# A change to a kernel

A Trainium2 kernel in raw Bass. Each change is traced through the code before it is run; then its result is given, and at the end why.

## The inputs

From the reference program:

~~~python
D_MODEL = 1024
BATCH = 1
SEQ = 512
DEPTH = 2
GRID_W = 64
CTX_LEN = 256
F32 = jnp.float32
EPS = 1e-6
NEG = -1e30
N_MOD = 9
FFN_RESIDUAL = 0.5
D_FF = 256 * math.ceil(8 * D_MODEL / 3 / 256)
HEAD_DIM = 64
A_Q_HEADS = D_MODEL // (2 * HEAD_DIM)
A_KV_HEADS = max(1, A_Q_HEADS // 4)
WINDOW = 128
BLOCK = 128
ROPE_BASE = 10000.0
R_DIM = 64
R_HEADS = D_MODEL // (2 * R_DIM)
R_CHUNK = 128
R_MIN_EXP = 5.0
A_Q_W = A_Q_HEADS * HEAD_DIM
A_KV_W = A_KV_HEADS * HEAD_DIM
R_W = R_HEADS * R_DIM
Q_WIDTHS = (A_Q_W, R_W, R_W)
KV_WIDTHS = (A_KV_W, A_KV_W, R_W, R_W)
Q_SIDE = sum(Q_WIDTHS)
IN_W = Q_SIDE + sum(KV_WIDTHS)
MIX_W = A_Q_W + R_W
HY_EMB = 33
HY_ORDER = 64
HY_SHORT = 3
HY_MAX_DECAY = math.log(1e-2) / 0.3
HY_MIN_DECAY = math.log(1e-2) / 1.5
N_EVEN = (DEPTH + 1) // 2
N_ODD = DEPTH // 2
kernel_name = 'hybrid_swa_retention_hyena_prefix_dit'
_drawn_inputs = setup_inputs
def setup_inputs(seed: int = 0) -> dict:
    key = jax.random.key(seed)
    ks = iter(jax.random.split(key, 32))
    D = D_MODEL
    def nrm(shape, s):
        return jax.random.normal(next(ks), shape, F32) * s
    expo = jnp.arange(R_HEADS, dtype=F32) + R_MIN_EXP
    decay0 = jnp.log(2.0 ** expo - 1.0)
    return {
        'x': nrm((BATCH, SEQ, D), 1.0),
        'c': nrm((BATCH, D), 1.0),
        'ctx': nrm((BATCH, CTX_LEN, D), 1.0),
        'c_ctx': nrm((D,), 1.0),
        'w_mod': nrm((DEPTH, D, N_MOD * D), 0.5 * D ** -0.5),
        'b_mod': nrm((DEPTH, N_MOD * D), 0.02),
        'norm_pre': 1.0 + nrm((DEPTH, 3, D), 0.02),
        'norm_post': 1.0 + nrm((DEPTH, 3, D), 0.02),
        'ffn_gate': nrm((DEPTH, 2, D, D_FF), D ** -0.5),
        'ffn_up': nrm((DEPTH, 2, D, D_FF), D ** -0.5),
        'ffn_down': nrm((DEPTH, 2, D_FF, D), D_FF ** -0.5),
        'mix_w_in': nrm((N_EVEN, D, IN_W), D ** -0.5),
        'attn_sink': nrm((N_EVEN, A_Q_HEADS), 0.5),
        'ret_decay': decay0 + nrm((N_EVEN, 2, R_HEADS), 0.1),
        'mix_w_out': nrm((N_EVEN, MIX_W, D), MIX_W ** -0.5),
        'hy_w_in': nrm((N_ODD, D, 3 * D), D ** -0.5),
        'hy_b_in': nrm((N_ODD, 3 * D), 0.02),
        'hy_short_w': nrm((N_ODD, HY_SHORT, 3 * D), HY_SHORT ** -0.5),
        'hy_short_b': nrm((N_ODD, 3 * D), 0.02),
        'hy_f0': nrm((N_ODD, HY_EMB, HY_ORDER), HY_EMB ** -0.5),
        'hy_fb0': nrm((N_ODD, HY_ORDER), 0.1),
        'hy_f1': nrm((N_ODD, HY_ORDER, HY_ORDER), HY_ORDER ** -0.5),
        'hy_fb1': nrm((N_ODD, HY_ORDER), 0.1),
        'hy_f2': nrm((N_ODD, HY_ORDER, HY_ORDER), HY_ORDER ** -0.5),
        'hy_fb2': nrm((N_ODD, HY_ORDER), 0.1),
        'hy_f3': nrm((N_ODD, HY_ORDER, 2 * D), 0.05 * HY_ORDER ** -0.5),
        'hy_freq': 1.0 + nrm((N_ODD, HY_ORDER), 0.02),
        'hy_bias': nrm((N_ODD, D), 1.0),
        'hy_w_out': nrm((N_ODD, D, D), D ** -0.5),
    }
def setup_inputs(seed=0):
    import zlib
    import numpy as np
    out = dict(_drawn_inputs(seed))
    spreads = {}
    factors = {'norm_pre': 3.172,
     'norm_post': 5.307,
     'attn_sink': 64.0,
     'hy_b_in': 6.024,
     'hy_short_b': 5.597,
     'hy_fb0': 4.56,
     'hy_fb1': 4.791,
     'hy_fb2': 2.941,
     'hy_freq': 8.0}
    for name, (base, spread) in spreads.items():
        noise = np.random.default_rng([zlib.crc32(name.encode()), seed]).standard_normal(out[name].shape)
        drawn = base * np.exp(spread * noise) if base else spread * noise
        out[name] = jnp.asarray(drawn.astype(out[name].dtype))
    for name, factor in factors.items():
        out[name] = (out[name] * factor).astype(out[name].dtype)
    return out
~~~

## The kernel

This version passes the check below. Parts that the changes do not touch are left out, as marked.

~~~python
from contextlib import ExitStack
import math
import numpy as np
import concourse.bass as bass
from concourse import mybir
F32 = mybir.dt.float32
F32R = mybir.dt.float32r
ALU = mybir.AluOpType
ACT = mybir.ActivationFunctionType
AX = mybir.AxisListType
P = 128
D = 1024
KT = D // P
SEQ = 512
CTX = 256
ALL = SEQ + CTX
# ... lines 17 to 19 left out
HEAD = 64
HEADS = 8
EPS = 1e-6
NEG = -1e30
QK_SCALE = HEAD ** -0.5
RING = 4
# ... lines 26 to 28 left out
G_LOW = -2 * P
G_W = 11 * P
HB = 256
POS_TILES = 8
HID = 64
# ... lines 34 to 36 left out
NMOD = 9
SHIFT, SCALE, GATE = range(3)
AK, AV, AQ, RV, RK, RQ, RG = [12], [13], [0, 1, 2, 3], [18, 19, 20, 21], [14, 15, 16, 17], [4, 5, 6, 7], [8, 9, 10, 11]
ORDER = RG[:1] + RQ + RG[1:] + RK + RV + AV + AK + AQ
WITH_CTX = AK + AV + RV + RK
ROTATED = [t for t in ORDER if t in AK + AQ + RK + RQ]
VALUES = RV + AV
# ... lines 44 to 65 stand in the diff
    body(0, False)
    if unrolled:
        for i in range(1, n - 1):
            body(i, False)
    elif n > 2:
# ... lines 71 to 78 left out
def build(nc, io):
# ... lines 80 to 108 left out
        return next(s.cols for _, s in stages if s.first <= b < s.first + s.blocks)
    with ExitStack() as ctx:
        def sb(name, shape, dt=F32):
            return ctx.enter_context(nc.sbuf_tensor(name, shape, dt))
        def sem(name):
            return ctx.enter_context(nc.semaphore(name))
        with ExitStack() as r:
            taper = r.enter_context(nc.sbuf_tensor("taper", [P, 4, 2, 512], F32))
            pos = r.enter_context(nc.sbuf_tensor("pos", [P, 512], F32))
            hid_w = r.enter_context(nc.sbuf_tensor("hid_w", [P, 3, P], F32))
            hid = r.enter_context(nc.sbuf_tensor("hid", [P, 512], F32))
            hid_arg_t = r.enter_context(nc.sbuf_tensor("hid_arg_t", [P, 512], F32))
            turns = r.enter_context(nc.sbuf_tensor("turns", [P, 512], F32))
        with ExitStack() as r:
            h_hi = r.enter_context(nc.sbuf_tensor("h_hi", [P, KT, SEQ], F32R))
            h_lo = r.enter_context(nc.sbuf_tensor("h_lo", [P, KT, SEQ], F32R))
        filt = sb("filt", [P, 3, 4, 512])
# ... lines 126 to 133 stand in the diff
        b_mod = sb("b_mod", [P, 2, NMOD, KT])
        g_pre = sb("g_pre", [P, 2, 3, KT])
        g_post = sb("g_post", [P, 2, 3, KT])
        c_cols = sb("c_cols", [P, KT, 2])
        c_silu = sb("c_silu", [P, KT, 32])
        ident = sb("ident", [P, P])
        ones = sb("ones", [P, P])
        eps = sb("eps", [P, 1])
        prod = sb("prod", [P, 2, SEQ])
        square = sb("square", [P, 2, SEQ])
        sumsq = sb("sumsq", [P, SEQ])
        rms = sb("rms", [P, 4])
        rinv = sb("rinv", [P, 4])
        full = sb("full", [P, 2, SEQ])
# ... lines 148 to 150 left out
        head_ones = sb("head_ones", [P, P])
        fb = sb("fb", [P, 4])
        sink = sb("sink", [P, HEADS])
        ret = sb("ret", [P, 2 * HEADS])
        log_decay = sb("log_decay", [P, 2 * HEADS])
        ls = sb("ls", [P, 6, 2 * HEADS])
        stats = sb("stats", [P, 2, 8])
# ... lines 158 to 164 left out
        def rb(name, shape, dt=F32):
            return scopes[-1].enter_context(nc.sbuf_tensor(name, shape, dt))
        with region():
# ... lines 168 to 171 left out
            silu = square
# ... lines 173 to 175 left out
        with region():
            rv = rb("rv", [P, ALL // P, 512])
            rk = rb("rk", [P, 4, ALL])
# ... lines 179 to 186 stand in the diff
                hc_lo = rb("hc_lo", [P, KT, CTX], F32R)
                rope = rb("rope", [P, 2, SEQ])
                rg = rb("rg", [P, 4, SEQ])
            with region():
# ... lines 191 to 200 stand in the diff
            made = rb("made", [P, 3, 4, 512])
            taps1 = rb("taps1", [P, POS_TILES, 512])
            f3 = rb("f3", [P, D])
# ... lines 204 to 220 left out
        psum = ctx.enter_context(nc.psum_tensor("psum", [P, 8, 512], F32))
        DOWN_BANK, STAT, RBC, MODP, MODT = (4, 3), 4, 5, 6, 7
# ... lines 223 to 228 left out
        mod_used, mod_row_ready, mod_turned, mod_ready = map(
            sem, ("mod_used", "mod_row_ready", "mod_turned", "mod_ready"))
# ... lines 231 to 239 left out
        side_loaded, padded, dve_step = sem("side_loaded"), sem("padded"), sem("dve_step")
# ... lines 241 to 243 left out
        probs_turned, probs_t_ready, pv_done = map(sem, ("probs_turned", "probs_t_ready", "pv_done"))
        att_hi_ready, att_out_ready, ret_hi_ready, ret_out_ready = map(
            sem, ("att_hi_ready", "att_out_ready", "ret_hi_ready", "ret_out_ready"))
        ls_in, ls_exp = sem("ls_in"), sem("ls_exp")
# ... lines 248 to 254 stand in the diff
        taper_landed = [sem(f"taper_landed{i}") for i in range(4)]
        part_sum, odd_ready, filt_ready = map(sem, ("part_sum", "odd_ready", "filt_ready"))
        odd_part = raw[:, 2:4, :].rearrange("p b (a c) -> p (b a) c", c=512)
# ... lines 258 to 262 left out
        osq_ready, osum_ready, orms_ready, oval_ready = map(sem, ("osq_ready", "osum_ready", "orms_ready", "oval_ready"))
        def products(eng, step_sem, step, c, i, part, t0, t1, done, before):
            def flat(v):
# ... lines 266 to 277 left out
            def make(n):
                nonlocal step
                eng.tensor_tensor(terms[n], pairs[n][0], pairs[n][1], ALU.mult).then_inc(step_sem, 1)
                step += 1
                made[n] = step
            def add(n, last=False):
# ... lines 284 to 300 left out
        def _(sp):
# ... lines 302 to 306 left out
            for q in range(PAIRS):
                if q >= 4:
                    sp.wait_ge(taps_ready, 2 * (q - 3))
                sp.dma_start(taper[:, q % 4], io["decay"][q]).then_inc(taper_landed[q % 4], 16)
# ... lines 311 to 357 left out
        def _(pe):
# ... lines 359 to 599 left out
                        norm_spread(CTX, CTX_RBC, ctx_wide)
                after(ORDER[-1])
            def attention_retention():
# ... lines 603 to 609 stand in the diff
                    q = aq[:, h // 2, n * P:n * P + P]
                    if u >= 2:
                        pe.wait_ge(probs_t_ready, u - 1)
                    a = 2 * (u % 2)
                    pe.matmul(psum[:, a, 0:(hi - lo) * P], q, k[:, lo * P:hi * P], start=True, stop=True)
                    pe.matmul(psum[:, a + 1, 0:CTX], q, k[:, SEQ:ALL], start=True, stop=True).then_inc(scores_ready, 1)
                def turn(u):
                    a, w = 2 * (u % 2), window(u)[4] // P
                    pe.wait_ge(probs_ready, u + 1)
                    for t in range(w):
# ... lines 620 to 672 stand in the diff
                    pe.wait_ge(lo_split, RING + b + 1)
                    pe.wait_ge(result_read, at["p"] + 1)
                    for k in range(KT):
# ... lines 676 to 683 left out
            project(mix_out, lambda k: pe.wait_ge(att_out_ready, k + 1) if k < 4 else pe.wait_ge(ret_out_ready, k - 3))
# ... lines 685 to 687 left out
            def hyena():
                norm(SEQ, KT)
                at["h"] += KT
                def turn(d):
                    pe.wait_ge(u_t_ready, d + 1)
                    if d >= 2:
                        pe.wait_ge(u_ready, d - 1)
                    for t in range(4):
                        ins = pe.transpose(psum[:, 6 + d % 2, t * P:t * P + P], u_t[:, d, t * P:t * P + P], ident[:, :])
                    ins.then_inc(u_turned, 1)
# ... lines 698 to 740 left out
        def _(act):
            at = {"p": 0, "f": 0, "norm": 0, "xr": 0, "pre": 0, "stat": 0}
            def split_hi(b0, i, cols):
# ... lines 744 to 746 left out
                act.activation(w_hi[:, slot, 0:cols], raw[:, slot, 0:cols], ACT.Copy).then_inc(hi_split, 1)
# ... lines 748 to 755 left out
            def copy_odd(n):
# ... lines 757 to 759 left out
                act.activation(odd_part[:, n % 4, :], psum[:, 2 * (n % 2) + 1, :], ACT.Copy).then_inc(odd_ready, 1)
            def gate_up(s, T, beside=lambda i, j: None):
                b0, p0, f0 = s.first, at["p"], at["f"]
                def step(i, last):
                    for j in range(2):
                        ahead(s, i, 2 * j + 2, last)
                        ahead(s, i, 2 * j + 3, last)
                        bank = (p0 + 2 * j) % 4
                        act.wait_ge(block_done, RING + b0 + 4 * i + 2 * j + 1)
                        act.activation(silu[:, j, 0:T], psum[:, bank, 0:T], ACT.Silu).then_inc(silu_ready, 1)
                        act.wait_ge(result_read, BANKS + p0 + 4 * i + 2 * j + 2)
                        act.activation(act_hi[:, bass.ds(2 * i + j, 1), 0:T], prod[:, j:j + 1, 0:T],
                                       ACT.Copy).then_inc(act_hi_ready, 1)
# ... lines 773 to 802 left out
            def norm(T, added=False, bank=STAT):
# ... lines 804 to 809 left out
                act.activation(rms[:, 0:T // P], psum[:, bank, 0:T // P], ACT.Sqrt, bias=eps[:, 0:1],
                               scale=1.0 / D).then_inc(rms_ready, 1)
# ... lines 812 to 817 left out
            def adaln_tile(T, layer, i, who, hi, d):
# ... lines 819 to 822 left out
                act.activation(full[:, d % 2, 0:T], prod[:, d % 2, 0:T], ACT.Identity,
                               bias=mod[:, layer, 3 * i, who, d:d + 1],
                               scale=gain_in[:, layer, i, who, d:d + 1]).then_inc(full_ready, 1)
# ... lines 826 to 866 left out
            for dst, src in ((ident, "ident"), (b_mod, "b_mod"), (g_pre, "g_pre"), (g_post, "g_post"), (rot, "rot"),
                             (head_ones, "head_ones"), (sink, "sink"), (ret, "ret")):
                act.dma_start(dst[:], io[src]).then_inc(loaded, 16)
# ... lines 870 to 898 left out
            def mixer_in():
# ... lines 900 to 906 left out
                def ctx_in(tiles):
                    for d in tiles:
                        act.wait_ge(norm_ready, c0 + d + 1)
                        act.activation(y[:, d, CTX:SEQ], y[:, d, 0:CTX], ACT.Identity, bias=mod[:, 0, 3, 1, d:d + 1],
                                       scale=gain_in[:, 0, 1, 1, d:d + 1]).then_inc(full_ready, 1)
                        act.wait_ge(full_ready, c0 + d + 1)
                        act.activation(hc_hi[:, d, :], y[:, d, CTX:SEQ], ACT.Copy).then_inc(h_hi_ready, 1)
# ... lines 914 to 922 left out
                def turned():
                    nonlocal values
                    act.wait_ge(v_turned, values + 1)
                    dst = rv[:, :, values * P:values * P + P] if values < len(RV) else av
                    act.activation(dst[:, 0:4, :], psum[:, 6, :].rearrange("p (t c) -> p t c", t=4), ACT.Copy)
                    act.activation(dst[:, 4:6, :], psum[:, 7, 0:CTX].rearrange("p (t c) -> p t c", t=2),
                                   ACT.Copy).then_inc(v_ready, 1)
                    values += 1
                for n, tile in enumerate(ORDER):
                    b = mix_in.first + n
                    split_ahead(b)
                    if tile == RV[1]:
                        act.wait_ge(ls_in, 1)
                        act.activation(ls[:, 1, :], ls[:, 0, :], ACT.Exp, scale=-1.0).then_inc(ls_exp, 1)
                    if n and ORDER[n - 1] in VALUES:
                        turned()
                    if tile in ROTATED:
# ... lines 940 to 942 left out
                        act.activation(full[:, rotated % 2, :], psum[:, p % 4, :], ACT.Copy).then_inc(z_copied, 1)
# ... lines 944 to 952 left out
            def attention_retention():
                def exps(u):
                    w, i = window(u)[4], u % 2
# ... lines 956 to 962 stand in the diff
                    act.wait_ge(rsum_ready, u + 1)
                    act.activation(probs[:, i, 0:w], probs[:, i, 0:w], ACT.Copy, scale=stats[:, i, 5:6]).then_inc(probs_ready, 1)
# ... lines 965 to 994 stand in the diff
                    act.activation(h_hi[:, 4 + t, :], full[:, 0, :], ACT.Copy).then_inc(ret_hi_ready, 1)
# ... lines 996 to 1004 stand in the diff
                        normalize(s - 1)
                    if s < UNITS:
                        exps(s)
# ... lines 1008 to 1017 stand in the diff
                n0, p0 = KT * at["norm"], at["p"]
                warm_root()
                for d in range(KT):
# ... lines 1021 to 1023 left out
                    act.activation(square[:, d % 2, :], y[:, d, :], ACT.Square).then_inc(square_ready, 1)
# ... lines 1025 to 1031 left out
            ffn(ffns[2], SEQ, 0, 2, 0, x, True)
            ffn(ffns[3], SEQ, 1, 0, 0, x, True)
            def hyena():
# ... lines 1035 to 1041 stand in the diff
                                   ACT.Copy).then_inc(u_ready, 1)
                for n in range(24):
                    b = hy_in.first + n
                    if n < 22:
                        split_ahead(b)
                    d, kind = divmod(n, 3)
# ... lines 1048 to 1051 left out
                    act.activation(zp[:, n % 2, 1:SEQ + 1], psum[:, at["p"] % 4, :], ACT.Identity,
                                   bias=hy_cols[:, 0, col:col + 1]).then_inc(z_ready, 1)
# ... lines 1054 to 1057 left out
                    dst = x0[:, d, :] if kind == 2 else short[:, kind, :]
                    act.activation(dst, zp[:, n % 2, 1:SEQ + 1], ACT.Identity, bias=hy_cols[:, 4, col:col + 1],
                                   scale=hy_cols[:, 2, col:col + 1]).then_inc(mid_ready, 1)
# ... lines 1061 to 1063 left out
                for c in range(2):
                    if c:
                        act.wait_ge(lo_split, RING + hy_out.first)
                    for k in range(8):
                        act.wait_ge(uf_sum, 8 * c + k + 1)
                        act.activation(u_f[c][:, k // 4, k % 4, :], psum[:, k % 4, :], ACT.Copy).then_inc(uf_ready, 1)
                for d in range(KT):
# ... lines 1071 to 1076 left out
                    act.activation(h_hi[:, d, :], u_t[:, d, :], ACT.Copy).then_inc(g_hi_ready, 1)
# ... lines 1078 to 1084 left out
        def _(dve):
            at = {"p": 0, "f": 0, "norm": 0, "xr": 0, "pre": 0, "group": 0, "step": 0, "z": 3}
            dve.memset(ones[:, :], 1.0).then_inc(zeroed, 1)
            dve.memset(eps[:, :], EPS).then_inc(zeroed, 1)
# ... lines 1089 to 1102 left out
            def mod_copy(g):
                dve.wait_ge(mod_used, RING + 8 * g + 8)
                dve.tensor_copy(mod_row[:, :], psum[:, MODP, 0:256]).then_inc(mod_row_ready, 1)
            def mod_finish(g, layer, v):
                dve.wait_ge(mod_turned, g + 1)
                turned = psum[:, MODT, 0:256].rearrange("p (h j c) -> p c j h", h=2, j=4)
                for who in range(2):
                    dst = mod[:, layer, bass.ds(v, 1), who, :].rearrange("p o (j h) -> p (o j) h", h=2)
                    bias = b_mod[:, layer, bass.ds(v, 1), :].rearrange("p o (j h) -> p (o j) h", h=2)
                    ins = dve.tensor_tensor(dst, turned[:, who], bias, ALU.add)
                ins.then_inc(mod_ready, 1)
            def make_taps(some):
                for n in some:
                    q, half = divmod(n, 2)
# ... lines 1117 to 1119 left out
                    dve.tensor_tensor(taps[c][:, 4 * half + t, :], psum[:, 2 * (q % 2) + half, :], taper[:, q % 4, half, :],
                                      ALU.mult).then_inc(taps_ready, 1)
# ... lines 1122 to 1162 left out
            def gate_up(s, T, beside=lambda i, j: None):
                b0, p0, f0, g0 = s.first, at["p"], at["f"], at["group"]
                def step(i, last):
                    for j in range(2):
# ... lines 1167 to 1170 left out
                        bank = (p0 + 2 * j + 1) % 4
# ... lines 1172 to 1345 left out
            def seq(ins):
                ins.then_inc(dve_step, 1)
                at["step"] += 1
                dve.wait_ge(dve_step, at["step"])
# ... lines 1350 to 1403 left out
            def mixer_in():
# ... lines 1405 to 1414 left out
                def ctx_in(tiles):
                    for d in tiles:
                        dve.tensor_tensor(y[:, d, 0:CTX], cx[:, d, :], psum[:, CTX_RBC, 0:CTX], ALU.mult).then_inc(norm_ready, 1)
# ... lines 1418 to 1422 left out
                def beside(n):
# ... lines 1424 to 1430 left out
                    elif n == 6:
                        dve.wait_ge(rbc_ready, at["norm"])
                        ctx_in(range(KT))
                    elif n == 7:
                        ctx_in_lo(range(KT))
                def rotate(bank, tile):
                    nonlocal rotated
# ... lines 1438 to 1457 stand in the diff
                                src, dst = slice(HEAD * g, HEAD * g + HEAD), slice(HEAD * half, HEAD * half + HEAD)
                                ins = dve.tensor_tensor(ak[dst, 2 * g + half, 0:SEQ], prod[src, r, :], square[src, r, :], ALU.add)
                    ins.then_inc(roped, 1)
                    rotated += 1
                for n, tile in enumerate(ORDER):
# ... lines 1463 to 1467 left out
                    bank = at["p"] % 4
                    if tile in VALUES:
# ... lines 1470 to 1472 left out
                        dve.tensor_copy(sumsq[:, :], psum[:, bank, :]).then_inc(result_read, 1)
                        dve.tensor_copy(prod[:, 1, 0:CTX], psum[:, (bank + 1) % 4, 0:CTX]).then_inc(result_read, 1)
# ... lines 1475 to 1478 left out
                    elif tile in RG:
                        ins = dve.tensor_copy(rg[:, tile - RG[0], :], psum[:, bank, :])
                        ins.then_inc(result_read, 1)
                        at["p"] += 1
                    elif tile in WITH_CTX:
                        ctx_bank = (bank + 1) % 4
# ... lines 1485 to 1491 stand in the diff
                                    ins = dve.tensor_copy(ak[dst, 2 * g + half, SEQ:ALL], psum[src, ctx_bank, 0:CTX])
                            seq(ins)
                        rotate(bank, tile)
                        dve.sem_inc(result_read, 1)
                        at["p"] += 1
                    else:
                        rotate(bank, tile)
# ... lines 1499 to 1503 left out
            def attention_retention():
                dve.wait_ge(side_loaded, 32)
                def take(u):
                    h, n, lo, hi, w = window(u)
# ... lines 1508 to 1514 left out
                    dve.tensor_scalar(stats[:, i, 1:2], stats[:, i, 0:1], sink[:, h:h + 1], -1.0, ALU.max,
                                      ALU.mult).then_inc(scores_read, 1)
                def normalize(u):
                    w, i = window(u)[4], u % 2
                    dve.wait_ge(exp_ready, u + 1)
                    seq(dve.tensor_tensor(stats[:, i, 4:5], stats[:, i, 2:3], stats[:, i, 3:4], ALU.add))
                    dve.reciprocal(stats[:, i, 5:6], stats[:, i, 4:5]).then_inc(rsum_ready, 1)
                def att_out(t):
                    dve.wait_ge(att_hi_ready, t + 1)
# ... lines 1524 to 1547 stand in the diff
                    dve.reciprocal(full[:, 0, part], full[:, 1, part]).then_inc(dve_step, 1)
                    at["step"] += 1
                def finish(t):
                    dve.wait_ge(dve_step, at["step"])
                    seq(dve.tensor_tensor(prod[:, 0, :], prod[:, 0, :], full[:, 0, :], ALU.mult))
                    dve.tensor_tensor(full[:, 0, :], prod[:, 0, :], silu_g[:, t, :], ALU.mult).then_inc(oval_ready, 1)
                def ret_out(t):
                    dve.wait_ge(ret_hi_ready, t + 1)
                    dve.tensor_tensor(h_lo[:, 4 + t, :], full[:, 0, :], h_hi[:, 4 + t, :].bitcast(F32),
# ... lines 1557 to 1562 stand in the diff
                    if 1 <= s <= UNITS:
                        normalize(s - 1)
                    if s < UNITS:
                        take(s)
                    if s - INVERTED - 3 in PAIR_END:
                        ret_out(PAIR_END.index(s - INVERTED - 3))
                    for i in items_of(s):
                        if i < ITEMS:
# ... lines 1571 to 1576 left out
            def project(s):
                n0, b0 = KT * at["norm"], s.first
                seq(dve.memset(sumsq[:, :], 0.0))
                for d in range(KT):
# ... lines 1581 to 1588 left out
                    dve.tensor_tensor(sumsq[:, :], sumsq[:, :], square[:, d % 2, :], ALU.add).then_inc(square_used, 1)
# ... lines 1590 to 1601 left out
            def hyena():
# ... lines 1603 to 1607 left out
                for n in range(24):
# ... lines 1609 to 1613 left out
                    dst = x0[:, d, :] if kind == 2 else short[:, kind, :]
                    dve.wait_ge(mid_ready, n + 1)
                    dve.scalar_tensor_tensor(dst, zp[:, n % 2, 0:SEQ], hy_cols[:, 1, col:col + 1], dst, ALU.mult, ALU.add).then_inc(result_read, 1)
                    at["p"] += 1
                    dve.wait_ge(result_read, BANKS + at["p"])
                    dve.scalar_tensor_tensor(dst, zp[:, n % 2, 2:SEQ + 2], hy_cols[:, 3, col:col + 1], dst, ALU.mult, ALU.add).then_inc(conv_done, 1)
                    if kind == 1:
                        dve.wait_ge(conv_done, n + 1)
                        dve.tensor_tensor(u_t[:, d, :], short[:, 0, :], short[:, 1, :], ALU.mult).then_inc(u_t_ready, 1)
                def gate(n):
# ... lines 1624 to 1628 left out
                    dve.tensor_tensor(u_t[:, n, :], square[:, n % 2, :], x0[:, n, :], ALU.mult).then_inc(g_ready, 1)
# ... lines 1630 to 1651 left out
        def _(pool):
            def load_mods(layer):
                with pool.Fori(0, NMOD) as v:
                    for k in range(KT):
# ... lines 1656 to 1663 stand in the diff
            pool.wait_ge(roped, len(RQ) + len(RK))
            pool.dma_start(rope[:], io["rope"][:, 0:2]).then_inc(rope_landed, 16)
# ... lines 1666 to 1680 stand in the diff
            pool.wait_ge(block_done, RING + hy_in.first)
            pool.wait_ge(x_ready, 40)
            pool.dma_start(hy_cols[:, 0, :], io["hy_b_in"]).then_inc(side_loaded, 16)
# ... lines 1684 to 1686 left out
            pool.memset(zp[:], 0.0).then_inc(padded, 1)
# ... lines 1688 to 1699 left out
def constants():
    t = {}
    t["ident"] = np.eye(P, dtype=np.float32)
    half = HEAD // 2
# ... lines 1704 to 1726 left out
    dist = np.arange(G_W)[None] + G_LOW - 3 * P - np.arange(P)[:, None]
# ... lines 1728 to 1743 left out
    for half in range(2):
        t["pos"][HID * half:HID * half + EMB] = emb[:, order[half]]
    lo, hi = math.log(1e-2) / 1.5, math.log(1e-2) / 0.3
    deltas = np.abs(np.linspace(lo, hi, D, dtype=np.float32))
    decay = np.exp(-tt[:, None] * deltas[None]).astype(np.float32)[order].reshape(2, 4, P, 2, 512)
# ... lines 1749 to 1753 left out
    fwd = np.concatenate([np.cos(n * th), -np.sin(n * th)], 1)
# ... lines 1755 to 1798 left out
    for half in range(2):
# ... lines 1800 to 1818 left out
~~~

## The check

Each version is built for the chip and then run in the instruction-level simulator with its race detector on. The run must end, and the outputs must be finite and agree with the reference within bounds. A version can fail by a data race, a semaphore race, a deadlock, NaN or inf, wrong values, a read of memory that it has not written, or a refusal by the build. The simulator fills memory that was never written with NaN and refuses most reads of bytes that still belong to an earlier tile.

## Change 1, to the kernel above

~~~diff
--- before.py
+++ after.py
@@ -44,22 +44,21 @@
 FIRST_CTX = ORDER.index(RK[0])
 KEY_TILES = ALL // P
 UNITS = HEADS * (SEQ // P)
-ITEMS = HEADS * KEY_TILES
+ITEMS = HEADS // 2 * KEY_TILES
 ZERO = 3 * P - G_LOW
-LAG = 2
-PAIR_ITEMS = 2 * KEY_TILES
+LAG = 1
+ITEM_STEPS = UNITS - 4
 def items_of(s):
-    return range(min(ITEMS + LAG, ITEMS * s // UNITS), min(ITEMS + LAG, ITEMS * (s + 1) // UNITS))
+    return range(min(ITEMS + LAG, ITEMS * s // ITEM_STEPS), min(ITEMS + LAG, ITEMS * (s + 1) // ITEM_STEPS))
 def step_of(item):
     return next(s for s in range(2 * UNITS) if item in items_of(s))
-PAIR_END = [step_of(PAIR_ITEMS * (t + 1) - 1 + LAG) for t in range(HEADS // 2)]
-TABLE_AT = [step_of(KEY_TILES * h + 3) for h in range(HEADS)]
+PAIR_END = [step_of(KEY_TILES * (t + 1) - 1 + LAG) for t in range(HEADS // 2)]
+TABLE_AT = [step_of(KEY_TILES * t + 4) for t in range(HEADS // 2)]
 INVERTED = 3
 MIX_STEPS = PAIR_END[-1] + INVERTED + 4
-def sums_before(s):
-    return sum(end + 1 < s for end in PAIR_END)
 def window(u):
-    h, n = divmod(u, SEQ // P)
+    t, n, a = u // 8, u // 2 % 4, u % 2
+    h = 2 * t + a
     lo, hi = max(n - 1, 0), min(n + 2, SEQ // P)
     return h, n, lo, hi, (hi - lo) * P + CTX
 def stepped(eng, n, body, unrolled=False):
@@ -126,8 +125,13 @@
         term = sb("term", [P, 2, 1024])
         x = sb("x", [P, KT, SEQ])
         raw = sb("raw", [P, RING, 1024])
-        w_hi = sb("w_hi", [P, RING, 1024], F32R)
-        w_lo = sb("w_lo", [P, RING, 1024], F32R)
+        with ExitStack() as r:
+            w_hi = r.enter_context(nc.sbuf_tensor("w_hi", [P, RING, 1024], F32R))
+        spare_hi = sb("spare_hi", [P, RING, 1024])
+        with ExitStack() as r:
+            w_lo = r.enter_context(nc.sbuf_tensor("w_lo", [P, RING, 1024], F32R))
+        spare_lo = sb("spare_lo", [P, RING, 1024])
+        idle_hi, idle_lo = (v[:, 0:2, :].rearrange("p b c -> p (b c)") for v in (spare_hi, spare_lo))
         mod = sb("mod", [P, 2, NMOD, 2, KT])
         gain_in = sb("gain_in", [P, 2, 3, 2, KT])
         gain_out = sb("gain_out", [P, 2, 3, 2, KT])
@@ -179,8 +183,8 @@
             aq = rb("aq", [P, 4, SEQ])
             ak = rb("ak", [P, 4, ALL])
             with region():
-                rb("inner", [P, 28 * 256])
-                rq = rb("rq", [P, HEADS, SEQ])
+                rb("inner", [P, 32 * 256])
+                rq = rb("rq", [P, 4, SEQ])
                 av = rb("av", [P, ALL // P, P])
             with region():
                 hc_hi = rb("hc_hi", [P, KT, CTX], F32R)
@@ -191,10 +195,10 @@
                 mask = rb("mask", [P, MASK_W])
                 dist = rb("dist", [P, G_W])
                 probs = rb("probs", [P, 2, 640])
-                probs_t = rb("probs_t", [P, 2, 640])
-                corner = rb("corner", [P, P])
-                decay = rb("decay", [P, G_W])
-                decay_ctx = rb("decay_ctx", [P, 2, SEQ])
+                probs_t = rb("probs_t", [P, 4, 640])
+                corner = rb("corner", [P, 2, P])
+                decay_ctx = rb("decay_ctx", [P, 2, 2, SEQ])
+                decay = [idle_hi[:, 0:G_W], idle_lo[:, 0:G_W]]
         with region():
             rb("kept", [P, KT, CTX])
             taps0 = rb("taps0", [P, POS_TILES, 512])
@@ -248,7 +252,7 @@
         arg_ready, decay_exp = sem("arg_ready"), sem("decay_exp")
         ret_scores, att_ready, ret_done = sem("ret_scores"), sem("att_ready"), sem("ret_done")
         table_ready, rsum_ready = sem("table_ready"), sem("rsum_ready")
-        weighed = [square[:, 0, :], square[:, 1, :], sumsq[:, :]]
+        weighed = [square[:, 0, :], square[:, 1, :], sumsq[:, :], idle_hi[:, G_W:G_W + SEQ]]
         silu_g = term[:].rearrange("p a (b c) -> p (a b) c", c=SEQ)
         hid_landed, hid_sum, hid_arg, hid_ready = map(sem, ("hid_landed", "hid_sum", "hid_arg", "hid_ready"))
         f3_landed, dft_landed, taps_sum, taps_ready = map(sem, ("f3_landed", "dft_landed", "taps_sum", "taps_ready"))
@@ -603,7 +607,6 @@
                 pe.wait_ge(roped, len(ROTATED))
                 pe.wait_ge(v_ready, len(VALUES))
                 pe.wait_ge(result_read, at["p"] + BANKS)
-                ring = []
                 def score(u):
                     h, n, lo, hi, _ = window(u)
                     k = ak[:, 2 * (h // 4) + h % 2, :]
@@ -620,53 +623,54 @@
                         ins = pe.transpose(psum[:, a + t // 4, t % 4 * P:t % 4 * P + P], probs[:, u % 2, t * P:t * P + P],
                                            ident[:, :])
                     ins.then_inc(probs_turned, 1)
-                def pv(u):
-                    h, n, lo, hi, _ = window(u)
+                def pv(p):
+                    h, n, lo, hi, _ = window(2 * p)
                     keys = list(range(lo, hi)) + [4, 5]
-                    r0 = HEAD * (h % 2)
-                    pe.wait_ge(probs_t_ready, u + 1)
-                    if u % 8 == 0 and u:
-                        pe.wait_ge(att_out_ready, u // 8)
+                    g = HEAD * (h // 4)
+                    pe.wait_ge(probs_t_ready, 2 * p + 2)
+                    if p % 4 == 0 and p:
+                        pe.wait_ge(att_out_ready, p // 4)
                     for t, key in enumerate(keys):
-                        ins = pe.matmul(psum[r0:r0 + HEAD, 4, n * P:n * P + P],
-                                        av[:, key, HEAD * (h // 4):HEAD * (h // 4) + HEAD], probs_t[:, u % 2, t * P:t * P + P],
-                                        start=(t == 0), stop=(t == len(keys) - 1))
-                    ins.then_inc(pv_done, 1)
-                def ring_bank():
-                    if len(ring) >= 2:
-                        pe.wait_ge(*ring[-2])
-                    return 5 + len(ring) % 2
+                        for a in range(2):
+                            ins = pe.matmul(psum[HEAD * a:HEAD * a + HEAD, 4, n * P:n * P + P], av[:, key, g:g + HEAD],
+                                            probs_t[:, (2 * p + a) % 4, t * P:t * P + P],
+                                            start=(t == 0), stop=(t == len(keys) - 1))
+                            if t == len(keys) - 1:
+                                ins.then_inc(pv_done, 1)
                 def ret_score(i):
-                    h, j = divmod(i, KEY_TILES)
-                    pe.matmul(psum[:, ring_bank(), :], rk[:, h // 2, j * P:j * P + P], rq[:, h, :],
-                              start=True, stop=True).then_inc(ret_scores, 1)
-                    ring.append((att_ready, i + 1))
+                    t, j = divmod(i, KEY_TILES)
+                    pe.wait_ge(att_ready, 2 * i)
+                    for a in range(2):
+                        rows = slice(HEAD * a, HEAD * a + HEAD)
+                        pe.matmul(psum[:, 5 + a, :], rk[rows, t, j * P:j * P + P], rq[rows, t, :],
+                                  start=True, stop=True).then_inc(ret_scores, 1)
                 def ret_value(i):
-                    h, j = divmod(i, KEY_TILES)
-                    r0 = HEAD * (h % 2)
-                    pe.wait_ge(att_ready, i + 1)
-                    if i and i % PAIR_ITEMS == 0:
-                        pe.wait_ge(osq_ready, i // PAIR_ITEMS)
-                    pe.matmul(psum[r0:r0 + HEAD, 7, :], rv[:, j, h * HEAD:h * HEAD + HEAD], weighed[i % 3],
-                              start=(j == 0), stop=(j == KEY_TILES - 1)).then_inc(ret_done, 1)
+                    t, j = divmod(i, KEY_TILES)
+                    pe.wait_ge(att_ready, 2 * i + 2)
+                    if t and j == 0:
+                        pe.wait_ge(orms_ready, t)
+                    for a in range(2):
+                        h = 2 * t + a
+                        pe.matmul(psum[HEAD * a:HEAD * a + HEAD, 7, :], rv[:, j, h * HEAD:h * HEAD + HEAD],
+                                  weighed[2 * (i % 2) + a], start=(j == 0), stop=(j == KEY_TILES - 1)).then_inc(ret_done, 1)
                 def sums(t):
                     pe.wait_ge(osq_ready, t + 1)
-                    pe.matmul(psum[:, ring_bank(), :], head_ones[:, :], full[:, 0, :], start=True, stop=True).then_inc(osum_ready, 1)
-                    ring.append((orms_ready, t + 1))
+                    pe.matmul(psum[:, 7, :], head_ones[:, :], full[:, 0, :], start=True, stop=True).then_inc(osum_ready, 1)
                 for s in range(MIX_STEPS):
                     if s < UNITS:
                         score(s)
+                    if s - 1 in PAIR_END:
+                        sums(PAIR_END.index(s - 1))
                     for i in items_of(s):
                         if i < ITEMS:
                             ret_score(i)
+                    if 1 <= s <= UNITS:
+                        turn(s - 1)
+                    if s % 2 and 3 <= s <= UNITS + 1:
+                        pv((s - 3) // 2)
+                    for i in items_of(s):
                         if i >= LAG:
                             ret_value(i - LAG)
-                    if 1 <= s <= UNITS:
-                        turn(s - 1)
-                    if 2 <= s <= UNITS + 1:
-                        pv(s - 2)
-                    if s - 1 in PAIR_END:
-                        sums(PAIR_END.index(s - 1))
             def project(s, ready):
                 for d in range(s.blocks):
                     b = s.first + d
@@ -956,7 +960,7 @@
                     act.wait_ge(scores_read, u + 1)
                     act.activation(probs[:, i, 0:w], probs[:, i, 0:w], ACT.Exp, bias=stats[:, i, 1:2],
                                    accum_out=stats[:, i, 2:3])
-                    act.activation(stats[:, i, 3:4], sink[:, u // 4:u // 4 + 1], ACT.Exp,
+                    act.activation(stats[:, i, 3:4], sink[:, window(u)[0]:window(u)[0] + 1], ACT.Exp,
                                    bias=stats[:, i, 1:2]).then_inc(exp_ready, 1)
                 def normalize(u):
                     w, i = window(u)[4], u % 2
@@ -965,30 +969,32 @@
                 def copy_out(u):
                     a, w = 2 * (u % 2), window(u)[4]
                     act.wait_ge(probs_turned, u + 1)
-                    if u >= 2:
-                        act.wait_ge(pv_done, u - 1)
+                    if u >= 4:
+                        act.wait_ge(pv_done, 2 * (u // 2 - 1))
                     flat = psum[:, a:a + 2, :].rearrange("p b c -> p (b c)")
-                    act.activation(probs_t[:, u % 2, 0:w], flat[:, 0:w], ACT.Copy).then_inc(probs_t_ready, 1)
+                    act.activation(probs_t[:, u % 4, 0:w], flat[:, 0:w], ACT.Copy).then_inc(probs_t_ready, 1)
                 def att_out(t):
                     act.wait_ge(pv_done, 8 * t + 8)
                     act.activation(h_hi[:, t, :], psum[:, 4, :], ACT.Copy).then_inc(att_hi_ready, 1)
                 def table(h):
+                    t, a = divmod(h, 2)
                     act.wait_ge(arg_ready, h + 1)
-                    if h:
-                        act.wait_ge(att_ready, KEY_TILES * (h - 1) + 4)
-                        act.wait_ge(table_ready, 2 * h)
-                    act.activation(decay[:, 0:ZERO], dist[:, 0:ZERO], ACT.Exp, scale=log_decay[:, HEADS + h:HEADS + h + 1])
-                    act.activation(decay[:, ZERO + P:G_W], dist[:, ZERO + P:G_W], ACT.Exp, scale=log_decay[:, h:h + 1])
-                    act.activation(decay[:, ZERO:ZERO + P], corner[:, :], ACT.Exp).then_inc(decay_exp, 1)
+                    if t:
+                        act.wait_ge(att_ready, 2 * KEY_TILES * (t - 1) + 8)
+                        act.wait_ge(table_ready, 4 * t)
+                    d = decay[a]
+                    act.activation(d[:, 0:ZERO], dist[:, 0:ZERO], ACT.Exp, scale=log_decay[:, HEADS + h:HEADS + h + 1])
+                    act.activation(d[:, ZERO + P:G_W], dist[:, ZERO + P:G_W], ACT.Exp, scale=log_decay[:, h:h + 1])
+                    act.activation(d[:, ZERO:ZERO + P], corner[:, a, :], ACT.Exp).then_inc(decay_exp, 1)
                 def squares(t):
-                    act.wait_ge(ret_done, PAIR_ITEMS * (t + 1))
+                    act.wait_ge(ret_done, 2 * KEY_TILES * (t + 1))
                     if t:
                         act.wait_ge(ret_out_ready, t)
                     act.activation(prod[:, 0, :], psum[:, 7, :], ACT.Copy)
                     act.activation(full[:, 0, :], psum[:, 7, :], ACT.Square).then_inc(osq_ready, 1)
-                def root(t, bank):
+                def root(t):
                     act.wait_ge(osum_ready, t + 1)
-                    act.activation(full[:, 1, :], psum[:, bank, :], ACT.Sqrt, bias=eps[:, 0:1],
+                    act.activation(full[:, 1, :], psum[:, 7, :], ACT.Sqrt, bias=eps[:, 0:1],
                                    scale=1.0 / HEAD).then_inc(orms_ready, 1)
                 def ret_out(t):
                     act.wait_ge(oval_ready, t + 1)
@@ -996,9 +1002,10 @@
                 act.wait_ge(side_loaded, 32)
                 act.wait_ge(gate_ready, 2)
                 table(0)
+                table(1)
                 for s in range(MIX_STEPS):
-                    if s in PAIR_END:
-                        squares(PAIR_END.index(s))
+                    if s - 1 in PAIR_END:
+                        root(PAIR_END.index(s - 1))
                     if s >= 10 and (s - 10) % 8 == 0 and s <= UNITS + 2:
                         att_out((s - 10) // 8)
                     if 1 <= s <= UNITS:
@@ -1008,10 +1015,10 @@
                     if 1 <= s <= UNITS:
                         copy_out(s - 1)
                     if s in TABLE_AT[:-1]:
-                        table(TABLE_AT.index(s) + 1)
-                    if s - 1 in PAIR_END:
-                        t = PAIR_END.index(s - 1)
-                        root(t, 5 + (min(ITEMS, items_of(s).stop) + t) % 2)
+                        for a in range(2):
+                            table(2 * TABLE_AT.index(s) + 2 + a)
+                    if s in PAIR_END:
+                        squares(PAIR_END.index(s))
                     if s - INVERTED - 2 in PAIR_END:
                         ret_out(PAIR_END.index(s - INVERTED - 2))
             def project(s):
@@ -1035,7 +1042,7 @@
                 norm(SEQ)
                 adaln_in(SEQ, 1, 1, 0, h_hi)
                 act.wait_ge(side_loaded, 16 * 6)
-                act.wait_ge(padded, 3)
+                act.wait_ge(padded, 2)
                 def turned(d):
                     act.wait_ge(u_turned, d + 1)
                     act.activation(u[:, :, d * P:d * P + P], psum[:, 6 + d % 2, :].rearrange("p (t c) -> p t c", t=4),
@@ -1438,20 +1445,15 @@
                     r = rotated % 2
                     if tile in RQ[:1] + AK:
                         dve.wait_ge(rope_landed, 16 if tile == RQ[0] else 32)
-                    if tile == RQ[0]:
-                        dve.wait_ge(padded, 1)
                     dve.wait_ge(rot_ready, rotated + 1)
                     dve.tensor_tensor(prod[:, r, :], psum[:, bank, :], rope[:, 0, :], ALU.mult).then_inc(result_read, 1)
                     seq(dve.tensor_tensor(square[:, r, :], psum[:, 4 + r, :], rope[:, 1, :], ALU.mult))
                     at["p"] += 1
                     dve.wait_ge(result_read, BANKS + at["p"])
-                    if tile in AQ or tile in RK:
-                        dst = aq[:, tile, :] if tile in AQ else rk[:, tile - RK[0], 0:SEQ]
+                    if tile not in AK:
+                        dst = (aq[:, tile, :] if tile in AQ else rk[:, tile - RK[0], 0:SEQ] if tile in RK else
+                               rq[:, tile - RQ[0], :])
                         ins = dve.tensor_tensor(dst, prod[:, r, :], square[:, r, :], ALU.add)
-                    elif tile in RQ:
-                        for half in range(2):
-                            rows = slice(HEAD * half, HEAD * half + HEAD)
-                            ins = dve.tensor_tensor(rq[rows, 2 * (tile - RQ[0]) + half, :], prod[rows, r, :], square[rows, r, :], ALU.add)
                     else:
                         for g in range(2):
                             for half in range(2):
@@ -1485,7 +1487,7 @@
                         if tile in RK:
                             seq(dve.tensor_copy(rk[:, tile - RK[0], SEQ:ALL], psum[:, ctx_bank, 0:CTX]))
                         else:
-                            dve.wait_ge(padded, 2)
+                            dve.wait_ge(padded, 1)
                             for g in range(2):
                                 for half in range(2):
                                     src, dst = slice(HEAD * g, HEAD * g + HEAD), slice(HEAD * half, HEAD * half + HEAD)
@@ -1524,24 +1526,26 @@
                     dve.tensor_tensor(h_lo[:, t, :], psum[:, 4, :], h_hi[:, t, :].bitcast(F32),
                                       ALU.subtract).then_inc(att_out_ready, 1)
                 def corner_of(h):
-                    d = dist[:, ZERO:ZERO + P]
-                    seq(dve.tensor_scalar(corner[:, :], d, log_decay[:, h:h + 1], None, ALU.mult))
-                    dve.scalar_tensor_tensor(corner[:, :], d, log_decay[:, HEADS + h:HEADS + h + 1], corner[:, :], ALU.mult,
+                    d, c = dist[:, ZERO:ZERO + P], corner[:, h % 2, :]
+                    seq(dve.tensor_scalar(c, d, log_decay[:, h:h + 1], None, ALU.mult))
+                    dve.scalar_tensor_tensor(c, d, log_decay[:, HEADS + h:HEADS + h + 1], c, ALU.mult,
                                              ALU.min).then_inc(arg_ready, 1)
                 def weigh(i):
-                    h, j = divmod(i, KEY_TILES)
-                    dve.wait_ge(ret_scores, i + 1)
-                    if i >= 3:
-                        dve.wait_ge(ret_done, i - 2)
+                    t, j = divmod(i, KEY_TILES)
                     if j == 0:
-                        dve.wait_ge(table_ready, 2 * h + 1)
-                        if h + 1 < HEADS:
-                            corner_of(h + 1)
+                        dve.wait_ge(table_ready, 4 * t + 2)
                     if j == 4:
-                        dve.wait_ge(table_ready, 2 * h + 2)
-                    w = decay[:, ZERO - j * P:ZERO - j * P + SEQ] if j < 4 else decay_ctx[:, j - 4, :]
-                    bank = 5 + (i + sums_before(step_of(i))) % 2
-                    dve.scalar_tensor_tensor(weighed[i % 3], psum[:, bank, :], QK_SCALE, w, ALU.mult, ALU.mult).then_inc(att_ready, 1)
+                        dve.wait_ge(table_ready, 4 * t + 4)
+                    if i >= 2:
+                        dve.wait_ge(ret_done, 2 * i - 2)
+                    for a in range(2):
+                        dve.wait_ge(ret_scores, 2 * i + a + 1)
+                        w = decay[a][:, ZERO - j * P:ZERO - j * P + SEQ] if j < 4 else decay_ctx[:, a, j - 4, :]
+                        dve.scalar_tensor_tensor(weighed[2 * (i % 2) + a], psum[:, 5 + a, :], QK_SCALE, w, ALU.mult,
+                                                 ALU.mult).then_inc(att_ready, 1)
+                    if j == 0 and t + 1 < HEADS // 2:
+                        corner_of(2 * t + 2)
+                        corner_of(2 * t + 3)
                 def invert(t, part):
                     dve.wait_ge(orms_ready, t + 1)
                     part = slice(part * P, part * P + P)
@@ -1557,6 +1561,7 @@
                                       ALU.subtract).then_inc(ret_out_ready, 1)
                 dve.wait_ge(gate_ready, 2)
                 corner_of(0)
+                corner_of(1)
                 for s in range(MIX_STEPS):
                     if s >= 10 and (s - 10) % 8 == 0 and s <= UNITS + 2:
                         att_out((s - 10) // 8)
@@ -1656,8 +1661,6 @@
                         pool.wait_ge(mod_used, KT * (NMOD * layer + v) + k + 1)
                         pool.dma_start(mod_raw[:, k % RING, :], io["w_mod"][layer, v, k]).then_inc(mod_landed[k % RING], 16)
             load_mods(0)
-            pool.wait_ge(mod_used, RING + NMOD * KT)
-            pool.memset(rq[:], 0.0).then_inc(padded, 1)
             pool.wait_ge(block_done, RING + mix_in.first)
             pool.dma_start(rope[:], io["rope"][:, 2:4]).then_inc(rope_landed, 16)
             pool.memset(ak[:], 0.0).then_inc(padded, 1)
@@ -1666,15 +1669,18 @@
             pool.wait_ge(block_done, RING + mix_in.first + ORDER.index(AK[-1]) + 1)
             pool.dma_start(mask[:], io["mask"]).then_inc(side_loaded, 16)
             pool.dma_start(dist[:], io["dist"]).then_inc(side_loaded, 16)
-            for h in range(HEADS):
-                pool.wait_ge(decay_exp, h + 1)
-                pool.tensor_tensor(decay[:, ZERO:ZERO + P], decay[:, ZERO:ZERO + P], ident[:, :], ALU.add).then_inc(table_ready, 1)
-                if h:
-                    pool.wait_ge(att_ready, KEY_TILES * h)
-                for c in range(2):
-                    fwd, bwd = ZERO + CTX - c * P, ZERO - SEQ - c * P
-                    ins = pool.tensor_tensor(decay_ctx[:, c, :], decay[:, fwd:fwd + SEQ], decay[:, bwd:bwd + SEQ], ALU.add)
-                ins.then_inc(table_ready, 1)
+            for t in range(HEADS // 2):
+                for a in range(2):
+                    zero = decay[a][:, ZERO:ZERO + P]
+                    pool.wait_ge(decay_exp, 2 * t + a + 1)
+                    pool.tensor_tensor(zero, zero, ident[:, :], ALU.add).then_inc(table_ready, 1)
+                if t:
+                    pool.wait_ge(att_ready, 2 * KEY_TILES * t)
+                for a in range(2):
+                    for c in range(2):
+                        fwd, bwd = ZERO + CTX - c * P, ZERO - SEQ - c * P
+                        ins = pool.tensor_tensor(decay_ctx[:, a, c, :], decay[a][:, fwd:fwd + SEQ], decay[a][:, bwd:bwd + SEQ], ALU.add)
+                    ins.then_inc(table_ready, 1)
             pool.wait_ge(x_ready, 24)
             load_mods(1)
             pool.wait_ge(mod_used, RING + 2 * NMOD * KT)
~~~

### Trace

1. Hunks in order.
- Constants: ITEMS 24, LAG 1, ITEM_STEPS 28, new PAIR_END, TABLE_AT, window.
- w_hi and w_lo get same-size aliases spare_hi and spare_lo; idle_hi and idle_lo are their slots 0 and 1.
- inner grows to 32 KiB; rq shrinks to [P,4,SEQ].
- probs_t has 4 slots, corner 2, decay_ctx a pair; decay moves to the idle halves.
- weighed gains a fourth buffer, idle_hi[1408:1920].
- PE: pv by pairs in bank 4, scores in 5 and 6, values and sums in 7.
- ACT: sink index, copy_out, table, squares and root order.
- padded waits drop by one; rq is written densely; a Pool memset goes.
- DVE weigh and corner_of work in pairs; Pool builds tables in pairs.

2. Schedule. `items_of(s)` is 24s//28 to 24(s+1)//28. s=0 is empty, s=1 gives item 0, s=6 item 5, s=7 none, s=8 item 6, s=29 item 24. So item m falls at 7(m//6)+1+m%6. PAIR_END = [8,15,22,29], TABLE_AT = [5,12,19,26], MIX_STEPS = 36. The last DVE ret_out falls at 29+6 = 35, inside the loop.

3. Space. The rq group goes from 28+16+3 = 47 KiB to 32+8+3 = 43. Does the attention region still fit under inner? Without mask it was 5.5+5+5+0.5+5.5+4 = 25.5 under 28, leaving 2.5 for mask. Now it is 5.5+5+10+1+8 = 29.5 under 32, leaving 2.5 again. rq and av are not overrun.

4. Shifted overlays. With mask at 2.5 KiB at most, corner sits within 20.5–24 KiB, over rg (20–28). DVE runs `dve.wait_ge(gate_ready, 2)` before corner_of(0), and ACT has the same wait before table(0). probs_t now covers 13–23, over rope and part of rg. ACT's first copy_out follows a PE transpose issued after `pe.wait_ge(roped, len(ROTATED))`, so the rope reads are over. Which instructions produce gate_ready is left out; both users wait for its count of 2. The upper 3 KiB of decay_ctx lies above the 28 KiB hc/rope/rg region.

5. Are ring slots 0 and 1 really idle? The block counts before mix_in are left out in part. gate_up takes 4 blocks per step over 11 steps, 44 in all. Two FFNs precede, so with an even down count their sum is a multiple of 4. mix_in has 22 blocks, so mix_out.first is 2 mod 4. The hyena guard `if n < 22` over 24 blocks points to splitting two ahead, so mix_out blocks 0 and 1 wait in slots 2 and 3, and slots 0 and 1 hold the last two AQ blocks. ACT writes decay after `full[:, rotated % 2, :]` was copied from the last AQ product; the wait before that copy is omitted, but the copy needs the finished product. On this inference the slots are free.

6. Who takes the slots back? ACT writes w_hi slot 0 only in project, after squares(3), which waits `ret_done` 48. That covers PE's reads of weighed[3] and, through att_ready, DVE's reads of decay. Pool's decay reads precede table_ready 16, which weigh waited for. DVE's w_lo writes follow the same waits. decay[0] uses columns 0–1407 and weighed[3] 1408–1919 of 2048: disjoint, and each is written before its first read.

7. Removed padding. Full rows `rq[:, tile - RQ[0], :]` now get written, so no zeros are needed: `rk[rows, t, ...]` and `rq[rows, t, :]` contract 64 rows from partition 0 or 64. Does dropping the mod_used wait expose older bytes under rq? DVE's write follows `rot_ready`, a PE increment. The Trainium skill's TensorE page says matmuls complete in program order. Layer 0's mod products had to be complete for RQ[0] in the old version too, though their exact place on PE is left out. padded is now 1 for ak and 2 for zp; both printed waits match.

8. Row tiles. The Trainium skill's PSUM page forbids two row tiles in one bank at once. ret_score uses `psum[:, 5 + a, :]`, hence distinct banks. ret_score(i) waits att_ready 2i, so both banks have been read. DVE waits ret_scores 2i+1 for bank 5, then 2i+2 for bank 6, while PE may still write 6: different banks.

9. Accumulation. pv interleaves two groups in bank 4 on partitions 0–63 and 64–127; ret_value does so in bank 7. Would one start clear the other's bits? The same page limits the clear to the quadrants written, so the groups are independent. Earlier columns n keep their data and are already complete.

10. weighed reuse. Item i writes 2(i%2)+a; its predecessor is item i−2, and `ret_done, 2 * i - 2` counts exactly through it. Item 2 waits 2, item 23 waits 44. PE issues ret_value(i−2) with item i−1, one step earlier or more. No cycle.

11. pv. p=0 at s=3 waits probs_t_ready 2; p=15 at s=33 waits 32. copy_out(4) reuses slot 0 and waits pv_done 2, pair 0; u=31 waits 28, pair 13 (units 26 and 27), which matches 31−4 = 27. att_out(t) at s=10+8t waits 8t+8, reached by pv(4t+3) at s=8t+9. Both units of a pair share h//4, hence g. The sink index follows window.

12. Tables. Pool adds 4 to table_ready per pair. Weigh j=0 waits 4t+2, j=4 waits 4t+4. table(2) at s=5 waits arg_ready 3 (DVE step 1), att_ready 8 (item 3, step 4) and table_ready 4, so neither DVE nor Pool still reads the old decay. Middle: table(4) at s=12 waits att_ready 20; item 9 is weighed at s=11. Last: table(7) at s=19 waits att_ready 32; item 15 is at s=18. Pool rewrites decay_ctx after att_ready 12t. corner_of(2t+2) overwrites corner after table_ready 4t+2, which follows ACT's corner reads. Slices: fwd ends at 896+512 = 1408 and bwd starts at 0, both in bounds and clear of the zero block 640–767.

13. Bank 7 handover, a possible deadlock. ACT squares(0) ends step 8 after ret_done 12. PE step 9 runs score(9), sums(0), ret_score(7), turn(8), pv(3), then ret_value(6), which waits orms_ready 1. ACT step 9 begins with root(0), waiting osum_ready 1; sums(0) needs only osq_ready 1, already due in step 8. score(9) needs probs_t_ready 8, from ACT step 8. turn(8) needs normalize(8), after root(0). No cycle. At t=3, squares runs at 29, sums and root at 30.

14. prod and full. squares(1) at s=15 waits ret_out_ready 1; DVE ret_out(0) is at s=14 and ACT's at 13. The invert placement is partly left out, but it waits orms_ready, after PE read full[:,0].

15. Weighing. No printed wait, index or operand fails. The riskiest new access is ACT's write of decay into the ring slots; it closes by block parity and by `ret_done` 48 before reuse. The remaining doubt is the omitted split-ahead distance and block counts. The forecast is a pass.

Verdict before the run: it passes the check (chance of passing: 85 in 100).

### Result

The version passed the check. It also gave the right result on a Trainium2 chip.

## Why change 1 passed

A near version deadlocked:

~~~text
DeadlockException: Deadlock detected!
simulate(): machine quiescent with 55 timeline(s) still parked — deadlock:
  core 0 I-12793: parked on SemWait { wait: SyncWait { sync_type: semaphore, id: 153, ant_name: Some("probs_turned"), wait_mode: sem_ge_imm, wait_value: Some(9), wait_reg: None }, receive_overhead_ns: 4 }
  core 0 I-16378: parked on SemWait { wait: SyncWait { sync_type: semaphore, id: 156, ant_name: Some("att_hi_ready"), wait_mode: sem_ge_imm, wait_value: Some(1), wait_reg: None }, receive_overhead_ns: 7 }
[cut]
~~~

From that version to this one:

~~~diff
--- before.py
+++ after.py
@@ -660,15 +660,16 @@
                     if s < UNITS:
                         score(s)
+                    if s - 1 in PAIR_END:
+                        sums(PAIR_END.index(s - 1))
                     for i in items_of(s):
                         if i < ITEMS:
                             ret_score(i)
-                        if i >= LAG:
-                            ret_value(i - LAG)
                     if 1 <= s <= UNITS:
                         turn(s - 1)
                     if s % 2 and 3 <= s <= UNITS + 1:
                         pv((s - 3) // 2)
-                    if s - 1 in PAIR_END:
-                        sums(PAIR_END.index(s - 1))
+                    for i in items_of(s):
+                        if i >= LAG:
+                            ret_value(i - LAG)
             def project(s, ready):
                 for d in range(s.blocks):
@@ -1004,6 +1005,6 @@
                 table(1)
                 for s in range(MIX_STEPS):
-                    if s in PAIR_END:
-                        squares(PAIR_END.index(s))
+                    if s - 1 in PAIR_END:
+                        root(PAIR_END.index(s - 1))
                     if s >= 10 and (s - 10) % 8 == 0 and s <= UNITS + 2:
                         att_out((s - 10) // 8)
@@ -1017,6 +1018,6 @@
                         for a in range(2):
                             table(2 * TABLE_AT.index(s) + 2 + a)
-                    if s - 1 in PAIR_END:
-                        root(PAIR_END.index(s - 1))
+                    if s in PAIR_END:
+                        squares(PAIR_END.index(s))
                     if s - INVERTED - 2 in PAIR_END:
                         ret_out(PAIR_END.index(s - INVERTED - 2))
~~~

The easiest break was the handover of PSUM bank 7 between head pairs. At s=9, `items_of` gives item 7, so PE issues `ret_value(6)`, which waits `orms_ready` 1.

In the near version PE reached that wait before `turn(8)` and `sums(0)`. `sums(0)` feeds `root(0)`, the source of `orms_ready`, so PE waited on its own later work. ACT's `root(0)` also stood behind `copy_out(8)`. The message shows `probs_turned` 9, likely that `copy_out(8)`, and `att_hi_ready` 1, likely DVE's `att_out(0)`. PE's own wait is cut.

Here PE issues `sums(PAIR_END.index(s - 1))` before the value products, and ACT issues `root(PAIR_END.index(s - 1))` before `normalize(8)` and `copy_out(8)`. `osq_ready` 1 comes from `squares(0)`, now at the end of ACT step 8. Left at the head of that step, `squares(0)` would wait for `ret_done` 12 while `ret_value(5)` stood behind `turn(7)`, which needs `normalize(7)`: another cycle, not run.

The rule, from the code and in agreement with the two waits that the message shows: an engine must issue the producer of a value before its own wait that depends on that value.

The trace in hindsight. The forecast was right. Step 13 decided it: it walks `squares(0)`, `sums(0)`, `root(0)`, `turn(8)` and `ret_value(6)` in the right order and finds no cycle. Recounted: PAIR_END 8, 15, 22, 29; `ret_done` 12 for the first pair; `copy_out(31)` waits 28. Step 15 ranks the decay writes as riskiest, while the near version broke at the handover of step 13. Steps 3 and 4 rest on a mask size that is not printed, step 4 also on the unseen producers of `gate_ready`, step 5 on guessed block counts and split distance, step 6 on unseen splitting lines, step 7 on unseen mod products, step 14 on the unseen placement of `invert`. The clean simulator run settles these for the checker; the chip run gave the right result.

To carry over. When a pipelined loop reuses one PSUM bank for both accumulation and a follow-up sum, walk each engine's issue order through the boundary step, and check that the follow-up product and its reader come before every wait that depends on them.
